# A change to a kernel

A Trainium2 kernel in raw Bass. Each change is traced through the code before it is run; then its result is given, and at the end why.

## The inputs

From the reference program:

~~~python
D_MODEL = 1024
BATCH = 1
SEQ = 256
DEPTH = 2
HGRN_WIDTH = D_MODEL // 2
HGRN_HEAD_DIM = 128
HGRN_HEADS = HGRN_WIDTH // HGRN_HEAD_DIM
HGRN_CHUNK = 64
HGRN_PROJ = 4 * HGRN_WIDTH
RWKV_WIDTH = D_MODEL // 2
RWKV_HEAD_DIM = 64
RWKV_HEADS = RWKV_WIDTH // RWKV_HEAD_DIM
RWKV_DECAY_LORA = 64
RWKV_AAA_LORA = 64
RWKV_GATE_LORA = 128
RWKV_LN_EPS = 64e-5
RWKV_PROJ = 3 * RWKV_WIDTH + RWKV_DECAY_LORA + RWKV_AAA_LORA + RWKV_GATE_LORA
AR_PROJ = HGRN_PROJ + RWKV_PROJ
ATTN_HEADS = 8
ATTN_HEAD_DIM = D_MODEL // ATTN_HEADS
MOBA_BLOCK = 256
MOBA_TOPK = 3
MOBA_QCHUNK = 64
ROPE_THETA = 10000.0
D_FF = 4 * D_MODEL
PLE_DIM = 256
N_EVEN = (DEPTH + 1) // 2
N_ODD = DEPTH // 2
NORM_EPS = 1e-6
DEPTH_2 = 1
CHUNK = 64
D_MIX = D_MODEL
C_CONV = D_MIX // 4
CONV_WIDTH = 31
N_HEADS = 8
HEAD_DIM = 64
D_ATT = N_HEADS * HEAD_DIM
D_Q_LAT = 256
D_KV_LAT = 128
IDX_HEADS = 8
IDX_DIM = 64
TOPK_MAX = 256
Q_BLOCK = 128
C_POOL = D_MIX // 4
POOL_WINDOWS = (2, 4, 8, 16)
N_GROUPS = 4
def setup_inputs(seed=0):
    out = dict(first_inputs(seed))
    for name, value in second_inputs(seed + 1).items():
        if name != "x":
            out[name + "_2"] = value
    return out
def setup_inputs(seed=0):
    import zlib
    import numpy as np
    out = dict(_drawn_inputs(seed))
    spreads = {}
    factors = {'hgrn_lb': 3.672,
     'hgrn_onorm': 2.802,
     'rwkv_w2': 8.0,
     'rwkv_a2': 3.958,
     'rwkv_kk': 8.0,
     'rwkv_ka': 2.883,
     'rwkv_ln_w': 3.048,
     'rwkv_ln_b': 6.899,
     'q_norm': 8.0,
     'k_norm': 8.0,
     'norm1_g_2': 8.0,
     'conv_b_2': 8.0,
     'conv_ln_g_2': 8.0,
     'conv_ln_b_2': 8.0,
     'q_norm_g_2': 8.0,
     'kv_norm_g_2': 8.0,
     'w_uq_2': 3.973,
     'w_uk_2': 3.839,
     'pool_scale_2': 7.923,
     'norm2_g_2': 6.173,
     'router_g_b_2': 8.0,
     'router_e_b_2': 8.0}
    for name, (base, spread) in spreads.items():
        noise = np.random.default_rng([zlib.crc32(name.encode()), seed]).standard_normal(out[name].shape)
        drawn = base * np.exp(spread * noise) if base else spread * noise
        out[name] = jnp.asarray(drawn.astype(out[name].dtype))
    for name, factor in factors.items():
        out[name] = (out[name] * factor).astype(out[name].dtype)
    return out
~~~

## The kernel

This version passes the check below. Parts that the changes do not touch are left out, as marked.

~~~python
from contextlib import ExitStack
import numpy as np
import concourse.bass as bass
from concourse import mybir
P = 128
ALU = mybir.AluOpType
ACT = mybir.ActivationFunctionType
F32 = mybir.dt.float32
I32 = mybir.dt.int32
PART = mybir.dt.float32r
AX = mybir.AxisListType
D = 1024
S = 256
# ... lines 14 to 18 left out
RW_HEADS = 8
# ... lines 20 to 22 left out
N_EXP = 32
# ... lines 24 to 35 left out
MOD_UNITS = 12
# ... lines 37 to 39 left out
IN_GROUP = P // SLOTS_OF
# ... lines 41 to 43 left out
CONST_WIDTHS = [
    ("ident", P), ("eps", 1), ("ln_eps", 1), ("level", P * len(LEVELS)), ("strict", P), ("upto", P), ("ones", P), ("pairs", P),
# ... lines 46 to 58 left out
def offsets(table):
    at, out = 0, {}
    for name, width in table:
        out[name] = (at, at + width)
        at += width
    return out, at
def constants():
    at, n = offsets(CONST_WIDTHS)
    c = np.zeros((P, n), np.float32)
    def put(name, value):
        s, e = at[name]
# ... lines 70 to 77 left out
    put("pairs", s_ // 64 == t_ // 64)
    half = 64
    inv = np.power(np.float32(10000.0), -np.arange(half, dtype=np.float32) / half).astype(np.float32)
    ang = np.arange(S, dtype=np.float32)[:, None] * inv[None, :]
# ... lines 82 to 97 left out
        self.ap, self.full, self.freed, self.use = ap, full, freed, use
class Banks:
    def __init__(self, aps, full, freed):
        self.aps, self.full, self.freed, self.uses = aps, full, freed, {}
        self.at, self.taken, self.held = -1, [0] * len(aps), {}
    def take(self, pe, *name):
        self.at = (self.at + 1) % len(self.aps)
        while self.at in self.held.values():
            self.at = (self.at + 1) % len(self.aps)
        b, use = self.at, self.taken[self.at]
        self.taken[b] += 1
        assert name not in self.uses, name
        self.uses[name] = Bank(self.aps[b], self.full[b], self.freed[b], use)
        if use:
            pe.wait_ge(self.freed[b], use)
        return self.uses[name]
    def hold(self, pe, *name):
        bank = self.take(pe, *name)
        self.held[name] = self.at
# ... lines 117 to 119 left out
    def read(self, eng, *name):
        bank = self.uses[name]
        eng.wait_ge(bank.full, bank.use + 1)
        return bank
    def wait_read(self, eng, *name):
        bank = self.uses[name]
        eng.wait_ge(bank.freed, bank.use + 1)
class Chain:
    def __init__(self, eng, sem):
        self.eng, self.sem, self.n = eng, sem, 0
# ... lines 130 to 137 left out
def weight_units(a):
# ... lines 139 to 147 left out
    for c in W_IN_ORDER:
        width = 256 if c == 7 else 512
        units.append((("w_in", c), [(grid(0, KC, width), kcn(a["w_in_ar"][0][:, c * 512:c * 512 + width]))]))
# ... lines 151 to 183 left out
def build(nc, a, out):
    ctx = ExitStack()
    with ctx:
# ... lines 187 to 199 left out
        xn = sb("xn", NT * D)
# ... lines 201 to 214 left out
        def sem(name):
            if name not in sems:
                sems[name] = ctx.enter_context(nc.semaphore(name))
            return sems[name]
        banks_mem = [ctx.enter_context(nc.psum_tensor(f"bank{i}", [P, 512], F32)) for i in range(8)]
        bank_aps = [b[:, :] for b in banks_mem]
        banks = Banks(bank_aps, [sem(f"bank_full{i}") for i in range(8)], [sem(f"bank_freed{i}") for i in range(8)])
        def as_parts(name, at, cols):
            return nc.alloc_sbuf_tensor_at(name, [P, cols], PART, offset=at)[:, :]
# ... lines 224 to 226 left out
        ident, ones, pairs = c_("ident"), c_("ones"), c_("pairs")
# ... lines 228 to 237 left out
        def row(name, lo=0, hi=None):
# ... lines 239 to 241 left out
        def tiny(n):
            at = small_used[0]
            small_used[0] += n
            assert small_used[0] <= 896
            return small[:, at:at + n]
        def page(i, n=1):
            return arena[:, i * 1024:(i + n) * 1024]
        def half(i, n=1):
            return arena[:, i * 512:(i + n) * 512]
        def blocks(ap, j):
            return ap.rearrange("p (j t) -> p j t", j=j)
        def mid(ap, n):
            return ap.unsqueeze(1).to_broadcast([ap.shape[0], n, ap.shape[1]])
        def tail(ap, w):
            return ap.unsqueeze(2).to_broadcast([ap.shape[0], ap.shape[1], w])
        x3, xn3, hT3 = blocks(x[:, :], NT), blocks(xn[:, :], NT), blocks(hT[:, :], KC)
        vec_rows = page(18)[:, 0:2 * P]
        x_normed = blocks(page(9, 2), NT)
        const_first = cols_at["level"][0]
        shift_pad = [arena[:, i * 514:(i + 1) * 514].rearrange("p (b t) -> p b t", b=2) for i in range(2)]
        low = blocks(arena[:, 1028:1540], 2)
        r_mix, k_mix, v_mix, logdec, a_gate, g_out = (blocks(page(i), 4) for i in range(2, 8))
        cum8, log8 = blocks(page(8), 8), blocks(page(5), 8)
        kk, kk_sq, rk = (blocks(page(i), 4) for i in (9, 10, 11))
        ar = page(14, 2).rearrange("p (j t a s) -> p j t a s", j=4, t=NT, a=2)
        b_til, k_til, bonus = (blocks(page(i), 4) for i in (6, 3, 11))
        v_tok = blocks(page(0), NT)
        bk_tok = page(1).rearrange("p (b j s) -> p b j s", b=2, j=4)
        y_tok = blocks(page(6), NT)
# ... lines 271 to 278 stand in the diff
        h_end = [page(15)[:, 0:512], page(15)[:, 512:768]]
        st = page(16).rearrange("p (t h s) -> p t h s", t=NT, h=4)
        sx = blocks(mod_sum[:, :], 4)
        o_a = blocks(page(12), NT)
        q_tok, k_tok, v_att = (blocks(page(i, 2), NT) for i in (0, 2, 4))
        qT, kT = blocks(page(6, 2), HEADS), blocks(page(8, 2), HEADS)
        squares, sq = page(10, 4), page(12, 2)
        turn_tables = page(26).rearrange("p (i t a d) -> p i t a d", i=4, t=NT, a=2)
        prob, probT = blocks(page(14, 2), 8), page(16).rearrange("p (b k q) -> p b k q", b=4, k=2)
        relu = blocks(page(8, 2), 4)
        p_tok, pT = blocks(half(40), NT), blocks(half(41), 2)
        ple_raw, gate_s, ple_squares = (blocks(page(i, 2), NT) for i in (0, 2, 4))
        cond3 = blocks(cond_strips[:, :], KC)
# ... lines 292 to 317 left out
        unit_of = {name: i for i, (name, _) in enumerate(units)}
# ... lines 319 to 353 left out
        for i, (name, parts) in enumerate(units):
# ... lines 355 to 366 left out
        split_units = [("w_in", c) for c in W_IN_ORDER]
# ... lines 368 to 376 left out
        def act_low(at, n):
            late = at - act_early * S
            return actT_low_late[:, late:late + n] if late >= 0 else actT_low_early[:, at:at + n]
        split_no = {name: i for i, name in enumerate(split_units)}
        split_buffers, split_buffers_in = (
            [as_parts(f"split_high_{tag}{i}", arena_at + p_ * 4096, HALF) for i, p_ in enumerate(pages)]
# ... lines 383 to 385 left out
        high_taken_at = {tag: KC // 2 * i for i, tag in
                         enumerate((("h_mlp", 0), ("x_gate", 0), ("h_att",), ("h_mlp", 1), ("x_gate", 1)))}
# ... lines 388 to 392 left out
        def takes_features(name):
            return name[0] == "up" or (name[0] == "w_in" and name[1] != 2)
        def unit_columns(name):
            return 256 if name == ("w_in", 7) else 512
        def high_of(name, s):
            ap = (split_buffers_in if name[0] == "w_in" else split_buffers)[(2 * split_no[name] + s) % 4]
# ... lines 399 to 410 left out
        def strip(i):
            return slice(SLOTS_OF * i, SLOTS_OF * (i + 1))
# ... lines 413 to 452 left out
        def gather(side):
            mm = nc.tensor.matmul
            for k in range(KC):
                dst = mb[2 + k // 4][:, (k % 4) * P:(k % 4 + 1) * P]
                for t in range(NT):
                    last = mm(dst, xn3[:, t, k * P:(k + 1) * P], select[side][:, t, :], start=(t == 0),
# ... lines 459 to 469 left out
        def choose(side, first):
            for t in range(NT):
                chosen_rank = rank[:, t, bass.ds(first, IN_GROUP)]
                last = nc.vector.tensor_tensor(blocks(select[side][:, t, :], IN_GROUP), mid(c_("iota"), IN_GROUP),
                                               tail(chosen_rank, SLOTS_OF), ALU.is_equal)
            last.then_inc(sem("selected"), 1)
        def sparse_pe(pe, y_bank):
# ... lines 477 to 511 left out
            def group(turn, q, last=False):
                p2, e4 = turn * (2 * GROUPS_A_TURN), turn * (IN_GROUP * GROUPS_A_TURN)
                side, unit = q % 2, q * UNITS_A_GROUP
                for bank in range(2):
                    pe.wait_ge(moe_freed[bank], filled(p2, q, FIRST) - 1)
                    group_products(bank, turn, unit + IN_GROUP * bank, gathered_k, KC, slice(0, 512))
# ... lines 518 to 532 left out
                for n in range(2):
                    pe.wait_ge(moe_freed[2 + n], filled(p2, q, SECOND) - 1)
                    group_products(2 + n, turn, unit + 2 * IN_GROUP, actT_m, EC, slice(n * 512, (n + 1) * 512))
# ... lines 536 to 607 left out
        def sparse_act(act):
# ... lines 609 to 617 left out
            with act.Fori(0, GROUPS // GROUPS_A_TURN) as turn:
                p2 = turn * (2 * GROUPS_A_TURN)
                for q in range(GROUPS_A_TURN):
# ... lines 621 to 624 left out
                    s_.activation(pair_actT, mb[0], ACT.Copy).then_inc(moe_freed[0], 1)
        def load_vectors(eng, base, table, half_):
            eng.wait_ge(sem("vec_zero"), 1)
            at = 0
            for name, n in table:
                src = a[name]
                flat = src.rearrange("a b -> (a b)") if len(src.shape) == 2 else src
                eng.dma_start(vec_rows[at:at + n, base:base + P], flat.rearrange("(r c) -> r c", c=P))\
                    .then_inc(sem(f"vecs_landed{half_}"), 16)
                at += n
            assert at <= CONV_ROW
# ... lines 636 to 639 left out
        def _(pe):
            mm = nc.tensor.matmul
            def transposes(pairs_, bank):
                for dst, src in pairs_:
                    last = nc.tensor.transpose(dst, src, ident[0:src.shape[0], 0:src.shape[0]])
                last.then_inc(bank.full, 1)
            def norm_turn(tag, count, source=None):
                src = xn3 if source is None else source
                for c in range(KC // 2):
# ... lines 649 to 651 left out
                    transposes([(bank.ap[:, i * S + t * P:i * S + (t + 1) * P],
                                 src[:, t, (2 * c + i) * P:(2 * c + i + 1) * P])
# ... lines 654 to 662 left out
            def to_features(tag, w, act, kcs, cols):
                for c in range(0, len(cols), 2):
                    bank = banks.take(pe, *tag, c // 2)
                    for i, m in enumerate(cols[c:c + 2]):
# ... lines 667 to 686 left out
            def three_passes(dst, w_high, w_low, a_high, a_low, stationary_weights, start, stop):
                for i, (w, act) in enumerate(((w_high, a_high), (w_high, a_low), (w_low, a_high))):
                    pair = (w, act) if stationary_weights else (act, w)
                    last = mm(dst, *pair, start=(start and i == 0), stop=(stop and i == 2))
                return last
            def split_features(name, tag, after=(None, None), first=False, turned_as=None):
                n = unit_columns(name) // (2 * P)
                for s in range(2):
                    high, low_ = half_ready(name, s)
                    if s == 0 or n == 2:
                        bank = banks.take(pe, *tag, s)
                    for i in range(n):
                        m = slice(i * P, (i + 1) * P)
                        at = (i if n == 2 else s) * S
                        for k in range(KC):
                            a = slice(k * S, (k + 1) * S)
                            if first and s == 0 and i == 0 and k % 2 == 0:
                                pe.wait_ge(sem("turned_split"), k // 2 + 1)
                            if turned_as and s == 0 and i == 0 and k % 2 == 0:
                                banks.wait_read(pe, *turned_as, k // 2)
                            last = three_passes(bank.ap[:, at:at + S], high[:, k, m], low_[:, k, m],
                                                turned_high[:, a], turned_low[:, a], True, k == 0, k == KC - 1)
                    if s == 1 or n == 2:
                        last.then_inc(bank.full, 1)
                        half_read[(name, s)] = (bank.full, bank.use + 1)
                    else:
                        last.then_inc(sem("narrow_half_read"), 1)
                        half_read[(name, s)] = (sem("narrow_half_read"), 1)
                    if s == 1:
                        read_by(bank, *name)
                    if after[s]:
                        after[s]()
            def split_tokens(name, tag, after=(None, None), turned_as=None):
                pair = [banks.take(pe, *tag, t) for t in range(NT)]
                for s in range(2):
                    high, low_ = half_ready(name, s)
                    for t in range(NT):
                        for k in range(4):
                            a = slice((4 * s + k) * S + t * P, (4 * s + k) * S + (t + 1) * P)
# ... lines 726 to 741 left out
            def split_down(l, n, kb, pair):
                name = ("down", l, n, kb)
                for s in range(2):
                    high, low_ = half_ready(name, s)
                    for t in range(NT):
                        for k in range(4):
                            at = (kb * KC + 4 * s + k) * S + t * P
                            last = three_passes(pair[t].ap, high[:, k, :], low_[:, k, :], actT_high[:, at:at + P],
                                                act_low(at, P), False, kb == 0 and s == 0 and k == 0,
# ... lines 751 to 821 left out
            def key_sums():
                pe.wait_ge(sem("kk_sq"), 1)
                bank = banks.take(pe, "kk")
                for t in range(NT):
                    for j in range(4):
                        at = t * RW_HEADS + 2 * j
                        last = mm(bank.ap[:, at:at + 2], kk_sq[:, j, t * P:(t + 1) * P], pairs[:, 0:P:64],
                                  start=True, stop=True)
                last.then_inc(bank.full, 1)
            def key_scales():
                pe.wait_ge(sem("kk_inverse"), 1)
                for c in range(2):
                    bank = banks.take(pe, "kr", c)
                    for i in range(2):
                        for t in range(NT):
                            for a in range(2):
                                at = t * RW_HEADS + 2 * (2 * c + i) + a
                                last = mm(bank.ap[64 * a:64 * a + 64, i * S + t * P:i * S + (t + 1) * P],
                                          kk_root[:, at:at + 1].to_broadcast([P, 64]), ident, start=True, stop=True)
# ... lines 841 to 846 left out
            def bonus_sums():
                pe.wait_ge(sem("rk_prod"), 1)
                for c in range(2):
                    bank = banks.take(pe, "bonus", c)
                    mm(bank.ap[:, :], pairs, page(11)[:, c * 512:(c + 1) * 512], start=True, stop=True)\
                        .then_inc(bank.full, 1)
            def gated_out():
# ... lines 854 to 857 left out
                for t in range(NT):
                    bank = banks.take(pe, "ho", t)
                    for h in range(HG_HEADS):
                        col = slice(h * P, (h + 1) * P)
# ... lines 862 to 882 left out
            def after_values():
                key_scales()
                scores(32)
            def after_gated_values():
                scores_across()
                value_turn()
            def after_half_gate():
                bonus_sums()
                gated_out()
            split_features(("w_in", 1), ("in", 1), (lambda: vector_columns(0, VECS1), None), first=True)
            split_features(("w_in", 0), ("in", 0))
            split_features(("w_in", 7), ("in", 7), (None, after_low))
            split_features(("w_in", 5), ("in", 5), (after_half_keys, lambda: scores(2)))
# ... lines 896 to 902 stand in the diff
                for c in units_:
                    w = blocks(weights(pe, "mod", c), KC)
                    for k in range(KC):
                        strip = slice(STRIP * (k % 4), STRIP * (k % 4 + 1))
                        at = MOD_UNITS - 1 - c
                        last = mm(mod_bank.ap[strip, :], cond3[:, k, at:at + STRIP], w[:, k, :],
                                  start=(c == 0 and k < 4), stop=(c == MOD_UNITS - 1 and k >= 4), skip_group_check=True)
                    if c < MOD_UNITS - 1:
                        last.then_inc(sem("mod_read"), 1)
                        unit_read[("mod", c)] = (sem("mod_read"), c + 1)
# ... lines 913 to 934 stand in the diff
                    bank = banks.take(pe, "ax", m, g)
                    for i in range(4):
                        last = mm(bank.ap[:, i * P:(i + 1) * P], ab[:, 4 * g + i, 0, :], inv[:, 4 * g + i, :],
                                  start=True, stop=True)
                    last.then_inc(bank.full, 1)
                modulation(n)
                for g in range(4):
                    banks.wait_read(pe, "ax", m, g)
                    bank = banks.take(pe, "xax", m, g)
                    for i in range(4):
                        last = mm(bank.ap[:, i * P:(i + 1) * P], a_inv[:, 4 * g + i, :], invT[:, 4 * g + i, :],
                                  start=True, stop=True)
                    last.then_inc(bank.full, 1)
                if m != LEVELS[-1]:
                    for g in range(4):
                        banks.wait_read(pe, "xax", m, g)
                        bank = banks.take(pe, "x", m, g)
                        transposes([(bank.ap[:, i * P:(i + 1) * P], invT[:, 4 * g + i, :]) for i in range(4)], bank)
# ... lines 953 to 956 left out
            def from_state(pair, t, a):
                for j in range(RW_PAIRS):
                    for half_ in range(2):
                        rows_ = slice(64 * half_, 64 * half_ + 64)
                        last = mm(pair[half_].ap[:, j * 64:(j + 1) * 64], ar[rows_, j, t, a, :], s1[rows_, j, :],
# ... lines 962 to 964 left out
            for t in range(NT):
                pair = [banks.take(pe, "w", t, half_) for half_ in range(2)]
                for half_ in range(2):
                    for j in range(RW_PAIRS):
                        h = 2 * j + half_
                        last = mm(pair[half_].ap[:, j * 64:(j + 1) * 64], ak[:, 8 * t + h, 0, :],
# ... lines 971 to 980 left out
                for h in range(RW_HEADS):
                    col = slice(h * 64, (h + 1) * 64)
                    last = mm(bank.ap[:, col], invT[:, 8 * t + h, :], w_sb[:, col], start=True, stop=True)
# ... lines 984 to 986 left out
                if t == 0:
                    bank = banks.take(pe, "state")
                    for j in range(4):
                        col = slice(j * P, (j + 1) * P)
                        mm(bank.ap[:, col], bk_tok[:, 0, j, :], sa_sb[:, col], start=True, stop=False)
                        last = mm(bank.ap[:, col], bk_tok[:, 1, j, :], v_tok[:, 0, col], start=False, stop=True)
                    last.then_inc(bank.full, 1)
                pair = [banks.take(pe, "y", t, half_) for half_ in range(2)]
                for half_ in range(2):
                    for j in range(RW_PAIRS):
                        col, h = slice(j * 64, (j + 1) * 64), 2 * j + half_
                        own = slice(h * 64, (h + 1) * 64)
                        mm(pair[half_].ap[:, col], ab[:, 8 * t + h, 1, :], sa_sb[:, own], start=(j == 0),
                           stop=False, skip_group_check=True)
                        last = mm(pair[half_].ap[:, col], ak[:, 8 * t + h, 1, :], v_tok[:, t, own], start=False,
# ... lines 1002 to 1020 left out
            def feed_forward(l):
# ... lines 1022 to 1029 left out
                for c in range(8):
                    split_features(("up", l, c), ("up", l, c), turned_as=("h_mlp", l) if c == 0 else None)
# ... lines 1032 to 1098 left out
            def turn_heads(tag, src):
                for c in range(4):
                    bank = banks.take(pe, tag, c)
                    transposes([(bank.ap[:, i * S + t * P:i * S + (t + 1) * P], src[:, t, (2 * c + i) * P:(2 * c + i + 1) * P])
# ... lines 1103 to 1121 left out
            for i, c in enumerate(MOD_ROWS):
# ... lines 1123 to 1163 left out
            for t in range(NT):
                for g in range(4):
                    bank = banks.take(pe, "idx", t, g)
                    rows_ = slice(64 * (g // 2), 64 * (g // 2) + 64)
                    for i in range(2):
                        j = 2 * (g % 2) + i
                        last = mm(bank.ap[:, i * S:(i + 1) * S], qiT[rows_, j, t * P:(t + 1) * P], kiT[rows_, :],
# ... lines 1171 to 1177 left out
            for g in range(4):
                bank = banks.take(pe, "qabs", g)
                rows_ = slice(64 * (g // 2), 64 * (g // 2) + 64)
                for i in range(2):
                    j = 2 * (g % 2) + i
                    last = mm(bank.ap[:, i * S:(i + 1) * S], w_ukT[rows_, j, :], q2T[rows_, j, :], start=True, stop=True)
# ... lines 1184 to 1195 left out
            for g in range(2):
                rows_ = slice(64 * g, 64 * g + 64)
                bank = banks.take(pe, "poolo", g)
                for c in range(2):
                    last = mm(bank.ap[rows_, c * S:(c + 1) * S], w[rows_, 2048 + c * 64:2048 + (c + 1) * 64],
                              pool_d[rows_, c, :], start=True, stop=True)
# ... lines 1202 to 1216 left out
            for g in range(2):
                rows_ = slice(64 * g, 64 * g + 64)
                for c in range(2):
                    bank = banks.take(pe, "yatt", g, c)
                    for i in range(2):
                        h = 2 * (2 * c + i) + g
                        last = mm(bank.ap[rows_, i * S:(i + 1) * S], w[:, 1536 + h * 64:1536 + (h + 1) * 64],
# ... lines 1224 to 1231 left out
            banks.at = -1
# ... lines 1233 to 1268 left out
            banks.at = -1
# ... lines 1270 to 1275 left out
            both = chosen.rearrange("p t n -> p (t n)")
            mm(bank.ap[:, 0:2 * N_EXP], c_("strict"), both, start=True, stop=False)
# ... lines 1278 to 1295 left out
        def _(dve):
# ... lines 1297 to 1299 left out
            def evacuate(dst, *name):
                bank = banks.read(dve, *name)
                v.tensor_copy(dst, bank.ap).then_inc(bank.freed, 1)
            def norm(k, rows_first=False):
                dve.wait_ge(sem("rms_root"), k)
                step(v.reciprocal(rstd, rstd))
                for t in range(NT):
                    dst, src = xn3[:, t, :], x3[:, t, :]
                    if rows_first:
                        dst, src = blocks(dst, KC), src.rearrange("p (q k) -> p k q", k=KC)
                    v.tensor_scalar(dst, src, rstd[:, t:t + 1], None, ALU.mult).then_inc(sem("normed"), 1)
# ... lines 1311 to 1332 left out
            def turned_lows(tag, chunks, scale=None):
                for c in chunks:
                    bank = banks.uses[(*tag, c)]
                    dve.wait_ge(sem("high_taken"), high_taken_at[tag] + c + 1)
                    if scale is None:
                        cols = slice(c * 512, (c + 1) * 512)
                        last = v.tensor_tensor(turned_low[:, cols], bank.ap, turned_high[:, cols].bitcast(F32), ALU.subtract)
                    else:
                        for i in range(2):
                            k = 2 * c + i
                            cols = slice(k * S, (k + 1) * S)
# ... lines 1344 to 1365 left out
            def first_low(c):
                cols = slice(c * 512, (c + 1) * 512)
# ... lines 1368 to 1371 left out
            for s_half in range(2):
# ... lines 1373 to 1376 left out
                split_low("w_in", 1, halves=(s_half,))
# ... lines 1378 to 1383 left out
            v.tensor_tensor(blocks(lb_d, 3), blocks(l3, 3), mid(lb, 3), ALU.subtract).then_inc(sem("lb_shifted"), 1)
            split_low("w_in", 0)
# ... lines 1386 to 1393 left out
            split_low("w_in", 7)
# ... lines 1395 to 1399 left out
            split_low("w_in", 5)
            for i in range(2):
                banks.wait_read(dve, "in", 0, i)
            def shift_mix(c, n, dst, b0):
# ... lines 1404 to 1406 left out
                for i in range(2):
                    last = v.scalar_tensor_tensor(dst[:, i, :], bank.ap[:, i * S:(i + 1) * S],
# ... lines 1409 to 1415 left out
            def take_scores(m):
                for t in range(NT):
                    bank = banks.read(dve, "hs", m, t)
                    mask = mid(level_mask(m) if m else ident, HG_HEADS).bitcast(I32)
# ... lines 1420 to 1441 left out
            split_low("w_in", 4, halves=(0,))
# ... lines 1443 to 1445 left out
            split_low("w_in", 4, halves=(1,))
# ... lines 1447 to 1450 left out
            split_low("w_in", 6, halves=(0,))
# ... lines 1452 to 1454 left out
            split_low("w_in", 6, halves=(1,))
# ... lines 1456 to 1464 left out
            split_low("w_in", 2, halves=(0,))
# ... lines 1466 to 1473 left out
            split_low("w_in", 2, halves=(1,))
# ... lines 1475 to 1487 left out
            split_low("w_in", 3, halves=(0,))
# ... lines 1489 to 1494 left out
            split_low("w_in", 3, halves=(1,))
# ... lines 1496 to 1498 left out
                last = v.scalar_tensor_tensor(rk[:, j, :], r_mix[:, j, :], v1("rwkv_rk", j), k_mix[:, j, :],
                                              ALU.mult, ALU.mult)
            last.then_inc(sem("rk_prod"), 1)
            bank = banks.read(dve, "hs", P)
            v.tensor_copy(sx, blocks(bank.ap, HG_HEADS)).then_inc(bank.freed, 1)
            step(v.tensor_tensor(page(6), page(9), page(6), ALU.mult))
            dve.wait_ge(sem("decays_exp"), 1)
            ar8 = page(14, 2).rearrange("p (i a s) -> p i a s", i=8, a=2)
            step(v.tensor_tensor(page(6), page(6), page(8), ALU.mult))
            step(v.tensor_tensor(page(3), page(3), page(8), ALU.mult))
            step(v.scalar_tensor_tensor(ar8[:, :, 0, :], blocks(page(9), 8), -1.0, blocks(page(5), 8), ALU.mult, ALU.mult))
            v.tensor_tensor(ar8[:, :, 1, :], blocks(page(2), 8), blocks(page(10), 8), ALU.mult).then_inc(sem("tilded"), 1)
            for c in range(2):
# ... lines 1512 to 1530 stand in the diff
                v.tensor_scalar(hg_ss, hg_ss, 1.0 / P, EPS, ALU.mult, ALU.add).then_inc(sem("hgrn_sq"), 1)
            gated_squares()
            def gated_norm():
                dve.wait_ge(sem("hgrn_root"), 1)
                step(v.reciprocal(hg_ss, hg_ss))
                o8 = blocks(page(12), 8)
                v.tensor_tensor(o8, o8, tail(hg_ss, P), ALU.mult).then_inc(sem("hgrn_normed"), 1)
            def gated_gate():
                for c in range(2):
                    bank = banks.read(dve, "ha", c)
                    for i in range(2):
                        h = 2 * c + i
                        last = v.scalar_tensor_tensor(hT3[:, h, :], bank.ap[:, i * S:(i + 1) * S], v1("hgrn_onorm", h),
                                                      hgT[:, h, :], ALU.mult, ALU.mult)
                    last.then_inc(bank.freed, 1)
            for m in LEVELS[1:]:
                for g in range(4):
                    bank = banks.read(dve, "xax", m, g)
                    v.copy_predicated(invT[:, 4 * g:4 * g + 4, :], mid(level_mask(m), 4).bitcast(I32),
# ... lines 1550 to 1554 left out
            def take_halves(dst, tag, t):
                for half_ in range(2):
                    bank = banks.read(dve, tag, t, half_)
                    v.tensor_copy(dst.rearrange("p (j a v) -> p j a v", a=2, v=64)[:, :, half_, :],
                                  blocks(bank.ap[:, 0:S], 4)).then_inc(bank.freed, 1)
            for t in range(NT):
                take_halves(w_sb, "w", t)
                evacuate(sa_sb, "sa", t)
# ... lines 1563 to 1598 left out
            def feed_forward(l):
                for c in range(8):
# ... lines 1601 to 1607 left out
                    for i in range(2):
# ... lines 1609 to 1611 left out
                        cols = slice(chunk * S, (chunk + 2) * S)
# ... lines 1613 to 1640 left out
                def add_gated(n):
                    for t in range(NT):
                        banks.wait_read(dve, "gate", l, n, t)
                        cols = slice(n * 512, (n + 1) * 512)
# ... lines 1645 to 1659 left out
            def make_tables():
                dve.wait_ge(sem("rows_landed"), 16 * len(ROWS))
                for q, gain in enumerate((row("q_norm"), row("k_norm"))):
                    for i, angle in enumerate(("cos", "sin")):
# ... lines 1664 to 1751 left out
            for k in range(TAPS):
                for c in range(2):
                    src = u_pad[:, c, k:k + S]
                    if k == 0:
                        last = v.tensor_scalar(conv_acc[:, c, :], src, conv_col[:, c, 0:1], v2("conv_b_2", c),
                                               ALU.mult, ALU.add)
                    else:
                        last = v.scalar_tensor_tensor(conv_acc[:, c, :], src, conv_col[:, c, k:k + 1],
# ... lines 1760 to 1808 left out
            step(v.tensor_tensor(conv_acc, conv_acc, mid(conv_m[:, 0, :], 2), ALU.subtract))
# ... lines 1810 to 1812 left out
            src, spare = pool_s[0], [pool_s[1], pool_s[2]]
            inv_n = blocks(c_("pool_inv"), 2)
            for n, w_ in enumerate((1, 2, 4, 8)):
                dst = spare[n % 2]
                step(v.tensor_tensor(dst[:, :, 16:], src[:, :, 16:], src[:, :, 16 - w_:16 - w_ + S], ALU.add))
                c, g = n // 2, slice(64 * (n % 2), 64 * (n % 2) + 64)
                step(v.tensor_tensor(pool_d[g, c, :], dst[g, c, 16:], inv_n[g, c, :], ALU.mult))
                src = dst
# ... lines 1821 to 1825 left out
            v.tensor_tensor(conv_acc, conv_acc, mid(conv_m[:, 0, :], 2), ALU.mult).then_inc(sem("conv_normed"), 1)
            for g in range(2):
                rows_ = slice(64 * g, 64 * g + 64)
                bank = banks.read(dve, "poolo", g)
                for c in range(2):
                    last = v.tensor_scalar(yT[rows_, 6 + c, :], bank.ap[rows_, c * S:(c + 1) * S],
                                           v2("pool_scale_2", c)[rows_, :], None, ALU.mult)
# ... lines 1833 to 1865 left out
            first = mid(c_("first"), NT)
            def one_hot(dst, logits, best, spare_):
                n = logits.shape[2]
                step(v.tensor_reduce(best, logits, AX.X, ALU.max))
                step(v.tensor_tensor(dst, logits, tail(best, n), ALU.is_equal))
                step(v.tensor_tensor(dst, dst, first[:, :, 0:n], ALU.mult))
                step(v.tensor_reduce(spare_, dst, AX.X, ALU.max))
                step(v.tensor_tensor(dst, dst, tail(spare_, n), ALU.is_equal))
# ... lines 1874 to 1910 left out
            for t in range(NT):
                dve.wait_ge(sem("rms_root"), 7 + t)
                step(v.reciprocal(rstd[:, t:t + 1], rstd[:, t:t + 1]))
                for n in range(2):
                    cols = slice(n * 512, (n + 1) * 512)
# ... lines 1916 to 1918 left out
        def _(act):
# ... lines 1920 to 1922 left out
            def evacuate(dst, func, *name, scale=1.0, width=512, bias=None):
                bank = banks.read(act, *name)
                src = bank.ap[:, 0:width]
                if len(dst.shape) == 3:
                    src = blocks(src, dst.shape[1])
                s.activation(dst, src, func, scale=scale).then_inc(bank.freed, 1)
# ... lines 1929 to 1932 left out
            def split_high(*name, halves=(0, 1)):
                for s in halves:
# ... lines 1935 to 1939 left out
                    nc.scalar.activation(high_of(name, s), half_of(slot(name), name, s), ACT.Copy)\
                        .then_inc(sem("split_high"), 1)
            def take_highs(tag, chunks, scale=None):
                for c in chunks:
                    bank = banks.read(act, *tag, c)
                    if scale is None:
                        last = s.activation(turned_high[:, c * 512:(c + 1) * 512], bank.ap, ACT.Copy)
                    else:
                        for i in range(2):
                            k = 2 * c + i
                            last = s.activation(turned_high[:, k * S:(k + 1) * S], bank.ap[:, i * S:(i + 1) * S],
                                                ACT.Copy, scale=scale(k))
                    last.then_inc(sem("high_taken"), 1)
            def take_turned(tag, scale, bias=None):
                for c in range(KC // 2):
                    bank = banks.read(act, tag, c)
                    for i in range(2):
                        k = 2 * c + i
                        kw = {} if bias is None else {"bias": bias(k)}
                        if scale is None:
                            last = s.activation(hT3[:, k, :], bank.ap[:, i * S:(i + 1) * S], ACT.Copy)
# ... lines 1961 to 1972 left out
            for s_half in range(2):
                for c in range(2 * s_half, 2 * s_half + 2):
                    bank = banks.read(act, "h_mix", c)
                    s.activation(turned_high[:, c * 512:(c + 1) * 512], bank.ap, ACT.Copy).then_inc(sem("first_high"), 1)
                split_high("w_in", 1, halves=(s_half,))
            act.wait_ge(sem("lb_shifted"), 1)
            s.activation(lb_e, lb_d, ACT.Exp).then_inc(sem("lb_exp"), 1)
            split_high("w_in", 0)
            banks.wait_read(act, "vec", 0)
            def shift_scale(c, n, b0):
# ... lines 1983 to 1988 left out
                for i in range(2):
                    last = s.activation(shift_pad[no % 2][:, i, 1:S + 1], bank.ap[:, i * S:(i + 1) * S], ACT.Copy,
                                        scale=v1("rwkv_mu", b0 + i))
                last.then_inc(sem("shift_scaled"), 1)
            for i in range(2):
                split_high("w_in", 7, halves=(i,))
                evacuate(hf[:, 2 * i:2 * i + 2, :], ACT.Sigmoid, "in", 1, i)
            for i in range(2):
                split_high("w_in", 5, halves=(i,))
                evacuate(hq[:, 2 * i:2 * i + 2, :], ACT.Silu, "in", 0, i)
# ... lines 1999 to 2005 left out
            split_high("w_in", 4)
            shift_scale(5, 0, 4)
            for tag, dst, col in (("lw", logdec, "rwkv_w0"), ("la", a_gate, "rwkv_a0")):
                for c in range(2):
                    bank = banks.read(act, tag, c)
                    for i in range(2):
                        j = 2 * c + i
                        last = s.activation(dst[:, j, :], bank.ap[:, i * S:(i + 1) * S], ACT.Sigmoid, bias=v1(col, j))
                    last.then_inc(bank.freed, 1)
            for c in range(2):
                evacuate(g_out[:, 2 * c:2 * c + 2, :], ACT.Copy, "lg", c)
# ... lines 2017 to 2021 left out
            split_high("w_in", 6)
            shift_scale(4, 0, 0)
            split_high("w_in", 2, halves=(0,))
            split_high("w_in", 2, halves=(1,))
# ... lines 2026 to 2035 left out
            split_high("w_in", 3, halves=(0,))
            shift_scale(6, 0, 8)
            split_high("w_in", 3, halves=(1,))
            shift_scale(6, 1, 10)
            act.wait_ge(sem("cum_ready"), 1)
            step(s.activation(page(5), page(5), ACT.Exp, scale=DECAY_SCALE))
            banks.read(act, "kk")
            step(s.activation(page(10), page(8), ACT.Exp, scale=DECAY_SCALE))
            step(s.activation(page(8), page(8), ACT.Exp, scale=-DECAY_SCALE))
            s.activation(s_scale, s_scale, ACT.Exp, scale=DECAY_SCALE).then_inc(sem("decays_exp"), 1)
            for t in range(NT):
                evacuate(hv[:, t, :], ACT.Copy, "hi", t)
            for t in range(NT):
                evacuate(v_tok[:, t, :], ACT.Copy, "vt", t)
            for i in range(2):
                if i == 1:
                    for t in range(NT):
                        evacuate(o_a[:, t, :], ACT.Copy, "ho", t)
# ... lines 2054 to 2062 stand in the diff
            s.activation(hg_ss, hg_ss, ACT.Sqrt).then_inc(sem("hgrn_root"), 1)
            for m in LEVELS[1:]:
                for g in range(4):
                    evacuate(a_inv[:, 4 * g:4 * g + 4, :], ACT.Copy, "ax", m, g)
                if m != LEVELS[-1]:
                    for g in range(4):
                        evacuate(inv[:, 4 * g:4 * g + 4, :], ACT.Copy, "x", m, g)
            evacuate(mod_sum[:, :], ACT.Copy, "mod")
            act.wait_ge(sem("rwkv_sq"), 1)
            s.activation(rw_ss, rw_ss, ACT.Sqrt).then_inc(sem("rwkv_root"), 1)
            def feed_forward(l):
                banks.read(act, "w_out" if l == 0 else "w_o", 0, 0)
                split_high("up", l, 0)
                take_highs(("h_mlp", l), range(KC // 2), lambda k: v1("mlp_norm", 8 * l + k))
# ... lines 2077 to 2080 left out
                for c in range(8):
# ... lines 2082 to 2085 left out
                    for i in range(2):
# ... lines 2087 to 2089 left out
                        evacuate(relu[:, n % 4, :], ACT.Relu, "up", l, c, i)
# ... lines 2091 to 2094 left out
                evacuate(pT, ACT.Copy, "pT", l)
                take_highs(("x_gate", l), (2, 3))
                for n in range(2):
                    for t in range(NT):
                        evacuate(ple_raw[:, t, n * 512:(n + 1) * 512], ACT.Copy, "ple", l, n, t)
# ... lines 2100 to 2106 left out
                def take_gate(n):
                    for t in range(NT):
                        evacuate(gate_s[:, t, n * 512:(n + 1) * 512], ACT.Sigmoid, "gate", l, n, t)
# ... lines 2110 to 2120 left out
            def attend(tag, probs, probsT, dst):
                n = 2 * HEADS
                for i in range(n + LAG):
# ... lines 2124 to 2129 left out
                    if i >= LAG:
# ... lines 2131 to 2139 left out
                        s.activation(probsT[:, i2 % 4, 0:t + 1, :], blocks(bank.ap[:, 0:(t + 1) * P], t + 1), ACT.Copy)\
                            .then_inc(bank.freed, 1)
                        if i2 >= 5 and (i2 - 5) % 4 == 0:
                            c = (i2 - 5) // 4
                            evacuate(dst[:, 2 * c:2 * c + 2, :], ACT.Copy, tag, "o", c)
                evacuate(dst[:, 6:8, :], ACT.Copy, tag, "o", 3)
# ... lines 2146 to 2148 left out
            for u, dst in enumerate((q_tok, q_tok, k_tok, k_tok, v_att, v_att)):
# ... lines 2150 to 2158 left out
                for t in range(NT):
# ... lines 2160 to 2166 left out
                    evacuate(dst[:, t, (u % 2) * 512:(u % 2 + 1) * 512], ACT.Copy, "qkv", u, t, scale=rstd[:, t:t + 1])
                if u == 4:
                    for c in range(4):
                        evacuate(qT[:, 2 * c:2 * c + 2, :], ACT.Copy, "qT", c)
            for c in range(4):
                evacuate(kT[:, 2 * c:2 * c + 2, :], ACT.Copy, "kT", c)
# ... lines 2173 to 2177 left out
            evacuate(sig_gate, ACT.Sigmoid, "av", 1)
            for i in range(2):
                evacuate(qiT[:, 2 * i:2 * i + 2, :], ACT.Copy, "qi", i)
            evacuate(kiT, ACT.Copy, "ki", 0, width=S)
            act.wait_ge(sem("pool_zero"), 1)
            bank = banks.read(act, "pool", 0)
            s.activation(pool_s[0][:, :, 16:], blocks(bank.ap, 2), ACT.Copy).then_inc(bank.freed, 1)
            evacuate(wi.rearrange("p t h -> p (t h)"), ACT.Copy, "wi", width=16)
            evacuate(w_ukT, ACT.Copy, "ukT")
# ... lines 2187 to 2192 left out
            evacuate(ckvT, ACT.Copy, "ckvT", width=S)
            for t in range(NT):
                for g in range(4):
# ... lines 2196 to 2198 left out
                    evacuate(rel[:, (n % 4) * 2:(n % 4) * 2 + 2, :], ACT.Relu, "idx", t, g)
            for i in range(2):
                evacuate(q2T[:, 2 * i:2 * i + 2, :], ACT.Copy, "q2", i)
            for g in range(4):
                bank = banks.read(act, "qabs", g)
                h0 = 4 * (g % 2) + g // 2
                s.activation(q_abs[:, h0:h0 + 3:2, :], blocks(bank.ap, 2), ACT.Copy).then_inc(bank.freed, 1)
# ... lines 2206 to 2212 left out
            for g in range(2):
                rows_ = slice(64 * g, 64 * g + 64)
                for c in range(2):
                    bank = banks.read(act, "yatt", g, c)
                    s.activation(yT[rows_, 2 + 2 * c:4 + 2 * c, :], blocks(bank.ap, 2)[rows_], ACT.Copy)\
                        .then_inc(bank.freed, 1)
            step(s.activation(warm, eps_col, ACT.Sqrt))
            for c in range(2):
                cols = slice(c * 512, (c + 1) * 512)
                for t in range(NT):
# ... lines 2223 to 2226 left out
                    s.activation(xT3[:, 4 * c:4 * c + 4, t * P:(t + 1) * P], blocks(bank.ap, 4), ACT.Copy)\
# ... lines 2228 to 2232 left out
            for t in range(NT):
                s.activation(blocks(xn3[:, t, :], KC), x3[:, t, :].rearrange("p (q k) -> p k q", k=KC), ACT.Copy,
# ... lines 2235 to 2254 left out
        def _(sp):
            for t in range(NT):
                sp.dma_start(x3[:, t, :], a["x"][0, t * P:(t + 1) * P, :]).then_inc(sem(f"x_landed{t}"), 16)
            for i, (name, parts) in enumerate(units):
# ... lines 2259 to 2266 left out
                for dst, src in parts:
                    sp.dma_start(dst(slot(name)), src).then_inc(landed[i % SLOTS], 16)
            sources = [a["exp_w1_2"][0], a["exp_w3_2"][0], a["exp_w2_2"][0]]
            def load_unit(first, i):
                kind, e = i % UNITS_A_GROUP // IN_GROUP, i % IN_GROUP
                sp.dma_start(blocks(moe_slot[unit_slot(i)], EC if kind == 2 else KC),
                             pkn(sources[kind][first + (IN_GROUP * (i // UNITS_A_GROUP) + e)]))\
# ... lines 2274 to 2284 left out
            with sp.If(crowded > SLOTS_OF):
# ... lines 2286 to 2296 left out
                def load_expert(e, i):
                    sp.dma_start(blocks(ring[:, i * UNIT:(i + 1) * UNIT], KC if i < 2 else EC), pkn(sources[i][e]))\
# ... lines 2299 to 2307 left out
            with sp.Else():
# ... lines 2309 to 2321 left out
                for m in range(EC):
                    for e in range(IN_GROUP):
                        i = unit_slot(a_turn - IN_GROUP + e)
                        src = sources[2][N_EXP - IN_GROUP + e].rearrange("(p k) n -> p k n", p=P)
                        sp.dma_start(blocks(moe_slot[i], EC)[:, m, :], src[:, m, :]).then_inc(sem(f"last_landed{m}"), 16)
# ... lines 2327 to 2331 left out
        def _(pool):
# ... lines 2333 to 2335 left out
            for name, n in ROWS:
                src = a[name]
                flat = src.rearrange("a b c -> (a b c)") if len(src.shape) == 3 else src.rearrange("a b -> (a b)")
# ... lines 2339 to 2346 left out
            for i, src in enumerate((a["mod_b_2"][0, 3 * D:4 * D], a["mod_b_2"][0, 4 * D:5 * D], a["norm2_g_2"][0])):
                pool.dma_start(gain2[:, 8 * i:8 * i + 8], src.rearrange("(p k) -> p k", p=P))\
# ... lines 2349 to 2357 left out
            for i, dst in enumerate((g1_row, g2_row)):
                part = a["mod_b_2"][0, (2 + 3 * i) * D:(3 + 3 * i) * D]
                pool.dma_start(dst, part.partition_broadcast(P)).then_inc(sem("gate_bias_landed"), 16)
# ... lines 2361 to 2386 left out
~~~

## The check

Each version is built for the chip and then run in the instruction-level simulator with its race detector on. The run must end, and the outputs must be finite and agree with the reference within bounds. A version can fail by a data race, a semaphore race, a deadlock, NaN or inf, wrong values, a read of memory that it has not written, or a refusal by the build. The simulator fills memory that was never written with NaN and refuses most reads of bytes that still belong to an earlier tile. The race detector takes semaphore waits and drains, with what follows from them, as order. Queue order serves between TensorE's matmuls and transposes, except in the row-tile case below; on another engine it does not order a compute instruction's write after an earlier compute instruction's read, whatever the distance. It also counts as data races, when nothing orders them, two engines on one PSUM bank and 32-partition quadrant, reads included; two matmuls from different row tiles of one tiling mode into one bank and quadrant; and two Pool instructions in which different Q7 cores both read or both write the same 16 partitions, the cores being counted from each operand's start partition. A wait on an engine's compute instruction covers its earlier compute instructions. Most reads of SBUF or PSUM bytes last written under another tensor's name are refused, padding included.

## Change 1, to the kernel above

~~~diff
--- before.py
+++ after.py
@@ -271,8 +271,8 @@
         w_sb, sa_sb = half(4), half(5)
         ab = page(19, 4).rearrange("p (i a s) -> p i a s", i=16, a=2)
         ak = page(23, 4).rearrange("p (i a s) -> p i a s", i=16, a=2)
-        inv, invT = blocks(page(16, 2), 16), blocks(xn[:, :], 16)
-        a_inv = blocks(page(8, 2), 16)
+        inv, invT = blocks(page(16, 2), 16), blocks(page(8, 2), 16)
+        a_inv = blocks(xn[:, :], 16)
         s1 = page(4)[:, 0:256].rearrange("p (j v) -> p j v", j=4)
         hq, hk, hf, hgT = (blocks(page(i), 4) for i in (12, 13, 14, 18))
         hv = blocks(page(17), NT)
@@ -896,7 +896,29 @@
             split_features(("w_in", 4), ("in", 4), (lambda: scores(4), after_receptance))
             split_features(("w_in", 6), ("in", 6), (lambda: scores(16), after_values))
             split_tokens(("w_in", 2), ("hi",), (lambda: scores(64), after_gated_values))
-            split_features(("w_in", 3), ("in", 3), (after_half_gate, None))
+            def pair_products(i, sources):
+                t, h = i // 8, i % 8
+                j, rows_ = h // 2, slice(64 * (h % 2), 64 * (h % 2) + 64)
+                for at, src in sources:
+                    last = mm(at, src[rows_, j, t * P:(t + 1) * P], ar[rows_, j, t, :, :], start=True, stop=True)
+                return last
+            def first_pairs():
+                after_half_gate()
+                pe.wait_ge(sem("tilded"), 1)
+                for b, src in enumerate((b_til, k_til)):
+                    bank = banks.take(pe, "bk", b)
+                    transposes([(bank.ap[:, j * P:(j + 1) * P], src[:, j, 0:P]) for j in range(4)], bank)
+                for i in range(8):
+                    bank = banks.take(pe, "pairs", i)
+                    pair_products(i, ((bank.ap[:, 0:S], b_til), (bank.ap[:, S:2 * S], k_til))).then_inc(bank.full, 1)
+                two_pairs("b", b_til)
+            def two_pairs(tag, src):
+                for i in (8, 9, 12, 13):
+                    bank = banks.take(pe, "pairs", tag, i)
+                    for n in range(2):
+                        last = pair_products(i + 2 * n, ((bank.ap[:, n * S:(n + 1) * S], src),))
+                    last.then_inc(bank.full, 1)
+            split_features(("w_in", 3), ("in", 3), (first_pairs, None))
             pe.wait_ge(sem("cond_ready"), 1)
             mod_bank = banks.hold(pe, "mod")
             def modulation(*units_):
@@ -913,22 +935,11 @@
                     else:
                         last.then_inc(mod_bank.full, 1)
                         read_by(mod_bank, "mod", c)
-            pe.wait_ge(sem("tilded"), 1)
-            for b, src in enumerate((b_til, k_til)):
-                bank = banks.take(pe, "bk", b)
-                transposes([(bank.ap[:, j * P:(j + 1) * P], src[:, j, 0:P]) for j in range(4)], bank)
-            for i in range(16):
-                t, h = i // 8, i % 8
-                j, rows_ = h // 2, slice(64 * (h % 2), 64 * (h % 2) + 64)
-                bank = banks.take(pe, "pairs", i)
-                for b, src in enumerate((b_til, k_til)):
-                    last = mm(bank.ap[:, b * S:(b + 1) * S], src[rows_, j, t * P:(t + 1) * P],
-                              ar[rows_, j, t, :, :], start=True, stop=True)
-                last.then_inc(bank.full, 1)
             pe.wait_ge(sem("inv_first"), 1)
             for g in range(4):
                 bank = banks.take(pe, "x", 1, g)
                 transposes([(bank.ap[:, i * P:(i + 1) * P], invT[:, 4 * g + i, :]) for i in range(4)], bank)
+            two_pairs("k", k_til)
             for n, m in enumerate(LEVELS[1:]):
                 for g in range(4):
                     banks.wait_read(pe, "x", LEVELS[n], g)
@@ -1512,19 +1523,29 @@
                 bank = banks.read(dve, "bonus", c)
                 v.tensor_tensor(page(11)[:, c * 512:(c + 1) * 512], bank.ap, page(4)[:, c * 512:(c + 1) * 512],
                                 ALU.mult).then_inc(bank.freed, 1)
-            for i in range(2):
-                banks.read(dve, "in", 3, i)
             step(v.tensor_copy(invT, mid(ident, 16)))
             both = const[:, cols_at["strict"][0]:cols_at["upto"][1]]
-            for i in range(16):
+            def take_two_pairs(dst, tag):
+                for i in (8, 9, 12, 13):
+                    bank = banks.read(dve, "pairs", tag, i)
+                    v.tensor_tensor(dst[:, i:i + 3:2].rearrange("p i a s -> p i (a s)"), blocks(bank.ap, 2), mid(both, 2),
+                                    ALU.mult).then_inc(bank.freed, 1)
+            for i in range(8):
                 bank = banks.read(dve, "pairs", i)
                 v.tensor_tensor(ab[:, i].rearrange("p a s -> p (a s)"), bank.ap[:, 0:S], both, ALU.mult)
+                if i == 0:
+                    banks.read(dve, "in", 3, 0)
                 v.tensor_tensor(ak[:, i].rearrange("p a s -> p (a s)"), bank.ap[:, S:2 * S], both, ALU.mult)\
                     .then_inc(bank.freed, 1)
-            for i in range(8, 16):
+            take_two_pairs(ab, "b")
+            for i in range(8):
                 banks.wait_read(dve, "pairs", i)
+            for i in (8, 9, 12, 13):
+                banks.wait_read(dve, "pairs", "b", i)
             v.copy_predicated(invT, mid(level_mask(1), 16).bitcast(I32), ab[:, :, 0, :]).then_inc(sem("inv_first"), 1)
             dve.wait_ge(sem("inv_first"), 1)
+            banks.read(dve, "in", 3, 1)
+            take_two_pairs(ak, "k")
             def gated_squares():
                 dve.wait_ge(sem("hgrn_squared"), 1)
                 step(v.tensor_reduce(hg_ss, blocks(page(13), 8), AX.X, ALU.add))
@@ -2054,9 +2075,9 @@
                     for t in range(NT):
                         banks.wait_read(act, "ho", t)
                     s.activation(page(13), page(12), ACT.Square).then_inc(sem("hgrn_squared"), 1)
+                    for b in range(2):
+                        evacuate(bk_tok[:, b], ACT.Copy, "bk", b)
                 evacuate(hgT[:, 2 * i:2 * i + 2, :], ACT.Silu, "in", 3, i)
-            for b in range(2):
-                evacuate(bk_tok[:, b], ACT.Copy, "bk", b)
             for g in range(4):
                 evacuate(inv[:, 4 * g:4 * g + 4, :], ACT.Copy, "x", 1, g)
             act.wait_ge(sem("hgrn_sq"), 1)
~~~

### Trace

1. The hunks in order.
   - Buffers: `invT` goes from `xn` to arena pages 8-9, and `a_inv` from pages 8-9 to `xn`.
   - PE: the `bk` transposes and pairs 0-7 now run inside the first-half callback of `w_in 3`. Pairs 8-15 become four two-pair banks for b, in the callback, and four for k, after the `x,1` transposes.
   - PE: the old block and its `tilded` wait are removed.
   - DVE: the two `in 3` waits are split up, the two-pair reads are added, and the k products land after `inv_first`.
   - ACT: the `bk` evacuations move ahead of the second `hgT` evacuation.

2. Can the `invT` copy overwrite pages 8-9 while they are still read? Page 8 is `cum8`, rewritten by ACT's Exp. DVE waits for `decays_exp` and then reads page 8 in two `step(...)` products. Page 9 is `kk`, read in the page 6 product and in `step(v.scalar_tensor_tensor(ar8[:, :, 0, :], blocks(page(9), 8)...`. All of these are `step` calls. The body of `step` is left out; its use in dependent chains such as Sqrt, reciprocal and multiply shows that it waits for its own instruction. The unstepped `tilded` product reads only pages 2 and 10. The copy is ordered.

3. Does `invT` live too long in pages 8-9? PE reads it last in `sa` for t=1. The printed later tenants are `relu` and `kT`, in later phases. Lines 1563-1598 are left out, but the work on `y` depends on `sa`. `a_inv` in `xn` is written in full by the four ACT `ax` evacuations (4 × 512 columns), each after `ax` is full. That is behind all PE work of `w_in 3`. PE reads it only after `wait_read("ax")`, so the bytes are fresh.

4. Bank run. Let `in 3,0` sit in bank x. The printed takes, modulo 8, are: bonus x+1, x+2; ho x+3, x+4; bk x+5, x+6; pairs 0 x+7; pairs 1 x; pairs 2 x+1; pairs 3 x+2; pairs 4 x+3; pairs 5 x+4; pairs 6 x+5; pairs 7 x+6; b8 x+7; b9 x; b12 x+1; b13 x+2; `in 3,1` x+3; mod x+4.
   Part of `gated_out` is left out, so an offset could shift, but the consumer order is what matters.
   - Pairs 1 needs `in 3,0` freed. ACT's i=0 trip evacuates it straight after `hi` and `vt`.
   - Pairs 4 needs `ho`, and pairs 6 needs `bk0`. ACT's i=1 trip takes `ho`, the square and then `bk`, all before `in 3,1`.
   With `bk` left after the second `hgT` evacuation there would have been a cycle, and the move removes it.

5. Can `tilded` now block PE with `in 3,1` not yet issued? DVE reaches `tilded` through both `split_low("w_in", 3...)` halves, `rk_prod`, `hs P` and `decays_exp`. ACT reaches `decays_exp` after both `split_high` halves. None of these reads an `in 3` bank. `bonus_sums` waits for `rk_prod`, which precedes `tilded`. No cycle shows here.

6. DVE's later waits. At i=0 it reads full for `in 3,0`, which PE incremented before the callback. The b reads follow pairs 7. `inv_first` needs only pairs 0-7 and b, so it does not hang on k.
   Next, the `x,1` banks are x+5, x+6, x+7 and x, skipping the held x+4. Their earlier users were pairs 6, pairs 7, b8 and b9, which DVE frees. k takes x+1, x+2, x+3 and x+5. Bank x+3 is freed by ACT's second `hgT` evacuation and x+5 by ACT's `x,1,0` evacuation. ACT waits for `hgrn_sq` only after all four `x,1` evacuations. DVE therefore gets k and goes on to `gated_squares`. The chain ends without a cycle.

7. Row tiles in one bank. `two_pairs` puts i and i+2 together: 8/10, 9/11, 12/14, 13/15. For 8 and 10, h=0 and 2, rows 0:64 both; for 13 and 15, h=5 and 7, rows 64:128 both. Each bank sees one row tile. Reuse by the other tile waits on `freed`.
   Each product starts its own 256 columns with `start=True` and accumulates nothing later. The Trainium skill's PSUM page says such a start clears written-bits over the bank but not the data, so the first 256 columns survive the second product.

8. Shapes. `dst[:, i:i+3:2]` is [P,2,2,128], merged to [P,2,256]. `blocks(bank.ap, 2)` is [P,2,256] and `mid(both, 2)` matches. For i=13 the slice gives 13 and 15. The union of the four covers 8-15 exactly once. There is one PSUM input and one SBUF input in fp32, legal on VectorE. Tag names such as ("pairs","b",8) are unique.

9. Do `ab`/`ak` writes land on split halves still in use? The page list of `split_buffers_in` is left out. A half is 8×256 words, two pages, so four halves equal pages 19-26 if laid out in order. `w_in 2` has split number 6 and uses buffers 0 and 1; `w_in 3` uses 2 and 3. `ab` (19-22) then covers buffers 0 and 1, whose PE readers precede pairs 0. `ak[0..7]` (23, 24) waits for `in 3,0`, and `ak[8..15]` (25, 26) waits for `in 3,1`. The waits fit that layout exactly.
   DVE's own reads of the high half in `split_low` precede PE's products, so the same full counts cover them. The skill's VectorE page warns that the automatic DRAIN after each DVE instruction does not make a same-engine read-after-write safe; here the order comes from semaphores.

10. RAW on `ab` and `invT`: the `freed` waits for pairs 0-7 and the four b banks cover every `ab` write, and the copy was a step. PE's `w` reads of `ak[8..15]` lie behind PE's `xax` waits on DVE frees issued after the k products.

11. `bk_tok` in page 1 overwrites `shift_pad` and `low`. PE waits for `tilded` before transposing and ACT waits for `bk` full, so DVE's shift reads and PE's low products are past. `k_til` in page 3 stays live until k; no printed instruction rewrites it sooner.

12. No fault follows from the printed lines. The riskiest access is the early `ak`/`ab` write over the split halves while `w_in 3`'s second half is still to be multiplied. `banks.read(dve, "in", 3, 0)` and `banks.read(dve, "in", 3, 1)` close it on the consistent layout. A pass is forecast, with the left-out page list as the remaining doubt.

Verdict before the run: it passes the check (chance of passing: 79 in 100).

### Result

The version passed the check. It also gave the right result on a Trainium2 chip.

## Why change 1 passed

A near version failed with a data race:

~~~text
PsumBankConflict: PSUM bank conflict (core 0): PE WRITE(bank6) and the earlier PE WRITE(bank6) both use PSUM bank 6, partitions 0-31, and nothing orders them: the earlier instruction is PE instruction #793 and engine PE is only synchronized with PE instructions through #778. PSUM collision: two Tensor Engine matmuls from different row tiles (stationary operands at SBUF partitions 0 and 64, tiling mode 64x128) write the same PSUM bank quadrant (partitions 0-127 and 0-127) without ordering. The PE array runs different row tiles of one tiling mode concurrently; on trn2 this is NRT error 1004 (PSUM_COLLISION) at 4 or more fp32 columns per matmul and silently wrong sums at 1-2 columns.
[cut]
~~~

From that version to this one:

~~~diff
--- before.py
+++ after.py
@@ -914,8 +914,8 @@
                 two_pairs("b", b_til)
             def two_pairs(tag, src):
-                for i in range(8, 16, 2):
+                for i in (8, 9, 12, 13):
                     bank = banks.take(pe, "pairs", tag, i)
                     for n in range(2):
-                        last = pair_products(i + n, ((bank.ap[:, n * S:(n + 1) * S], src),))
+                        last = pair_products(i + 2 * n, ((bank.ap[:, n * S:(n + 1) * S], src),))
                     last.then_inc(bank.full, 1)
             split_features(("w_in", 3), ("in", 3), (first_pairs, None))
@@ -1527,7 +1527,7 @@
             both = const[:, cols_at["strict"][0]:cols_at["upto"][1]]
             def take_two_pairs(dst, tag):
-                for i in range(8, 16, 2):
+                for i in (8, 9, 12, 13):
                     bank = banks.read(dve, "pairs", tag, i)
-                    v.tensor_tensor(dst[:, i:i + 2].rearrange("p i a s -> p i (a s)"), blocks(bank.ap, 2), mid(both, 2),
+                    v.tensor_tensor(dst[:, i:i + 3:2].rearrange("p i a s -> p i (a s)"), blocks(bank.ap, 2), mid(both, 2),
                                     ALU.mult).then_inc(bank.freed, 1)
             for i in range(8):
@@ -1541,5 +1541,5 @@
             for i in range(8):
                 banks.wait_read(dve, "pairs", i)
-            for i in range(8, 16, 2):
+            for i in (8, 9, 12, 13):
                 banks.wait_read(dve, "pairs", "b", i)
             v.copy_predicated(invT, mid(level_mask(1), 16).bitcast(I32), ab[:, :, 0, :]).then_inc(sem("inv_first"), 1)
~~~

The change could most easily have broken where one bank takes two products in `two_pairs`. `pair_products` slices its operands with `rows_ = slice(64 * (h % 2), 64 * (h % 2) + 64)`, so the parity of the head decides whether the stationary operand starts at partition 0 or 64. Both products go to `bank.ap` with no wait between them.

The near version looped over `range(8, 16, 2)` and called `pair_products(i + n, ...)`, so a bank held heads of both parities: products 8 and 9 (heads 0 and 1), for example. Its message reports two PE writes to bank 6 from stationary operands at partitions 0 and 64, tiling mode 64x128, with PE synchronized only through #778 for #793. It names no source line; the pair is likely the two trips of `for n in range(2)`.

Here `for i in (8, 9, 12, 13)` with `pair_products(i + 2 * n, ...)` pairs 8/10, 9/11, 12/14 and 13/15. Each bank then has one row tile, so queue order is enough. When a bank passes to the other tile, `take` waits on `freed`.

The rule comes from the message and from the Trainium skill's PSUM page: different row tiles of one tiling mode may not write one bank and quadrant unordered. The full version also gave the right result on a chip; the near version on a chip is not run.

The trace in hindsight. The forecast was right. Step 7 decided it: it lists 8/10, 9/11, 12/14, 13/15, finds rows 0:64 for heads 0 and 2 and rows 64:128 for heads 5 and 7, and closes reuse through `freed`; the recount agrees. Step 12 ranks the split-half overwrite as the riskiest access, while the near run shows that the row pairing was the nearer danger. Step 9 assumes the left-out page list, step 2 infers the left-out body of `step`, and step 4 counts banks past left-out lines of `gated_out`. The result settles for this version that no race or deadlock came from those places, but it does not confirm the assumed layout.

To carry over. When matmuls whose operands start at partition 0 or 64 are packed two to a PSUM bank, check that both products in each bank use the same row tile, and that a bank passing to the other tile waits for its release.
